# A change to a kernel

A Trainium2 kernel in Tile for eight cores. Each change is traced through the code before it is run; then its result is given, and at the end why.

## The inputs

From the reference program:

~~~python
D_MODEL = 1024
BATCH = 1
SEQ = 256
DEPTH = 2
D_MIX = D_MODEL
D_MLSTM = D_MIX // 2
D_SB = D_MIX - D_MLSTM
H_MLSTM = 4
DH_MLSTM = D_MLSTM // H_MLSTM
H_SB = 8
DH_SB = D_SB // H_SB
CONV_K = 4
MLSTM_CHUNK = 64
SB_BLOCK = 128
P_IN = 4 * D_MLSTM + 2 * H_MLSTM + 3 * D_SB
D_FF_DENSE = 2752
N_EXPERTS = 8
TOP_K = 2
D_FF_EXPERT = 3584
N_DENSE_LAYERS = (DEPTH + 1) // 2
N_MOE_LAYERS = DEPTH // 2
EPS = 1e-6
M_INIT = -1e30
kernel_name = 'hybrid_mlstm_stickbreak_moe'
_drawn_inputs = setup_float32
def setup_float32(seed: int = 0) -> dict:
    key = jax.random.key(0)
    ks = jax.random.split(key, 20)
    f32 = jnp.float32
    nrm = lambda k, shape, fan_in: jax.random.normal(k, shape, f32) * (fan_in ** -0.5)
    return {
        'x': jax.random.normal(ks[0], (BATCH, SEQ, D_MODEL), f32),
        'norm_mix_g': 1.0 + 0.02 * jax.random.normal(ks[1], (DEPTH, D_MODEL), f32),
        'w_in': nrm(ks[2], (DEPTH, D_MODEL, P_IN), D_MODEL),
        'b_igate': 0.1 * jax.random.normal(ks[3], (DEPTH, H_MLSTM), f32),
        'b_fgate': 3.0 + 3.0 * jax.random.uniform(ks[4], (DEPTH, H_MLSTM), f32),
        'conv_w': nrm(ks[5], (DEPTH, CONV_K, 2 * D_MLSTM), CONV_K),
        'conv_b': 0.02 * jax.random.normal(ks[6], (DEPTH, 2 * D_MLSTM), f32),
        'g_mlstm': 1.0 + 0.02 * jax.random.normal(ks[7], (DEPTH, D_MLSTM), f32),
        'g_sb': 1.0 + 0.02 * jax.random.normal(ks[8], (DEPTH, D_SB), f32),
        'w_out': nrm(ks[9], (DEPTH, D_MIX, D_MODEL), D_MIX),
        'norm_ffn_g': 1.0 + 0.02 * jax.random.normal(ks[10], (DEPTH, D_MODEL), f32),
        'ffn_w_gate': nrm(ks[11], (N_DENSE_LAYERS, D_MODEL, D_FF_DENSE), D_MODEL),
        'ffn_w_up': nrm(ks[12], (N_DENSE_LAYERS, D_MODEL, D_FF_DENSE), D_MODEL),
        'ffn_w_down': nrm(ks[13], (N_DENSE_LAYERS, D_FF_DENSE, D_MODEL), D_FF_DENSE),
        'w_router': nrm(ks[14], (N_MOE_LAYERS, D_MODEL, N_EXPERTS), D_MODEL),
        'moe_w_gate': nrm(ks[15], (N_MOE_LAYERS, N_EXPERTS, D_MODEL, D_FF_EXPERT), D_MODEL),
        'moe_w_up': nrm(ks[16], (N_MOE_LAYERS, N_EXPERTS, D_MODEL, D_FF_EXPERT), D_MODEL),
        'moe_w_down': nrm(ks[17], (N_MOE_LAYERS, N_EXPERTS, D_FF_EXPERT, D_MODEL), D_FF_EXPERT),
        'norm_final_g': 1.0 + 0.02 * jax.random.normal(ks[18], (D_MODEL,), f32),
    }
def setup_float32(seed=0):
    import zlib
    import numpy as np
    out = dict(_drawn_inputs(seed))
    spreads = {}
    factors = {'b_igate': 38.205,
     'conv_b': 3.439,
     'g_mlstm': 2.902,
     'norm_final_g': 8.381,
     'g_sb': 3.972,
     'norm_ffn_g': 3.289}
    for name, (base, spread) in spreads.items():
        noise = np.random.default_rng([zlib.crc32(name.encode()), seed]).standard_normal(out[name].shape)
        drawn = base * np.exp(spread * noise) if base else spread * noise
        out[name] = __import__('jax').numpy.asarray(drawn.astype(out[name].dtype))
    for name, factor in factors.items():
        out[name] = (out[name] * factor).astype(out[name].dtype)
    return out
def setup_inputs():
    return {k: jnp.asarray(v).astype(jnp.bfloat16) for k, v in setup_float32(0).items()}
~~~

## The kernel

This version passes the check below. Parts that the changes do not touch are left out, as marked.

~~~python
import math
from concourse import bass, mybir
from concourse.masks import make_identity
from concourse.kernels.custom_comms.mesh import tile_mesh_allgather_device, tile_mesh_alltoall_device
G = [list(range(8))]
C3 = ("core_a", "core_b", "hbm")
AF = mybir.ActivationFunctionType
ALU = mybir.AluOpType
BF = mybir.dt.bfloat16
F32 = mybir.dt.float32
EPS = 1e-6
SILU = "silu_and_others"
LNEXP = "natural_log_exp_and_others"
NEG = -1e30
WARM = 12
NW = 704
FFT = [(0, 128), (128, 128), (256, 88)]
SLOTS = 128
def input_shard_spec():
    return {
        "w_out": (None, None, C3),
        "ffn_w_gate": (None, None, C3),
        "ffn_w_up": (None, None, C3),
        "ffn_w_down": (None, C3, None),
        "moe_w_gate": (None, C3, None, None),
        "moe_w_up": (None, C3, None, None),
        "moe_w_down": (None, C3, None, None),
    }
def kernel(tc, ins, outs):
    nc = tc.nc
    V, S, PE, GP = nc.vector, nc.scalar, nc.tensor, nc.gpsimd
# ... lines 32 to 37 left out
    P, W, PSP = [p.__enter__() for p in pools]
    def ps(shape=(128, 512), dt=F32, tag="ps", bufs=4):
        return PSP.tile(list(shape), dt, name="ps", tag=tag, bufs=bufs)
    cnt = [0]
    def wt(shape, dt, name, bufs=1):
        return W.tile(list(shape), dt, name=name, tag=name, bufs=bufs)
    def allgather(o, i, pat="R p f -> S p R f"):
        tile_mesh_allgather_device(tc, o, i, pat, replica_groups=G)
    def gather2(*items):
        with tc.collective(replica_groups=G, shared_outs=[o[:] for o, _, _ in items], sems=len(items)) as cc:
            for sem, (o, i, pat) in zip(cc.sems, items):
                cc.remote_dma_broadcast_einops(o[:], i[:], remote_sem=sem, repeat=pat)
            for sem, (o, i, pat) in zip(cc.sems, items):
                cc.wait_inc(sem, 16, acquire=[o[:]])
    def gate(d, g, why="pace"):
        tc.add_manual_dep(
            d.ins, g.ins.name, mybir.DependencyInfo(mybir.DependencyClass.Sync, mybir.DependencyReason.DATA), reason=why
        )
    epsc = P.tile([128, 1], F32, name="epsc")
    V.memset(epsc[:], EPS)
    lneps = P.tile([128, 1], F32, name="lneps")
    V.memset(lneps[:], math.log(EPS))
    def rsq(o, i, eps=True):
        if eps:
            S.activation(o, i, AF.Ln, bias=epsc[0 : o.shape[0], :])
        else:
            S.activation(o, i, AF.Ln)
        return S.activation(o, o, AF.Exp, scale=-0.5)
    def tt(o, a, b, op):
        V.tensor_tensor(o, a, b, op)
    spid = nc.sync.partition_id()
    vpid = nc.vector.partition_id()
    iden = P.tile([128, 128], BF, name="iden")
    make_identity(nc, iden[:])
    blk = [None] * 14
    NB = 4
    NEXT = [0]
    def load_part3(b, w, after=None):
        c = slice(512 * (b % 7), 512 * (b % 7) + 512)
        if w < 2:
            t = P.tile([128, 8, 512], BF, name="mg", tag=("mg", "mu")[w], bufs=NB)
            src = ins[("moe_w_gate", "moe_w_up")[w]][0, 0, :, c].rearrange("(k p) n -> p k n", p=128)
        else:
            t = P.tile([128, 4, 1024], BF, name="md", tag="md", bufs=NB)
            src = ins["moe_w_down"][0, 0, c, :].rearrange("(k p) n -> p k n", p=128)
        h = t.shape[1] // 2
        for a in (0, h):
            d = nc.sync.dma_start(out=t[:, a : a + h], in_=src[:, a : a + h])
            if after is not None:
                gate(d, after)
        if w == 0:
            blk[b] = []
        blk[b].append(t)
    def load_next(n, after=None):
        for _ in range(n):
            load_part3(*divmod(NEXT[0], 3), after)
            NEXT[0] += 1
    L0cm = tc.sbuf_pool(name="l0", bufs=1, side="right")
    L0 = L0cm.__enter__()
    def load_win(wi, l, eng, pid, after=None, part=None):
        w = ins["w_in"]
        def col(off, n):
            return w[l, :, bass.ds(off, n)].rearrange("(k p) n -> p k n", p=128)
        m = pid // 2
        def one(dst, off, n):
            d = eng.dma_start(out=wi[:, :, dst : dst + n], in_=col(off, n))
            if after is not None:
                gate(d, after)
        if part != 1:
            one(448, pid * 64 + 2056, 64)
            one(512, pid * 64 + 2568, 64)
            d = eng.dma_start(out=ifg[:, l], in_=w[l, :, 2048:2056].rearrange("(k p) n -> p k n", p=128))
            if after is not None:
                gate(d, after)
# ... lines 112 to 120 left out
    ifg = P.tile([128, 2, 8, 8], BF, name="ifg")
    xt = L0.tile([128, 2, 1024], BF, name="xt", tag="xt")
    for t in range(2):
        nc.sync.dma_start(out=xt[:, t, :], in_=ins["x"][0, t * 128 : (t + 1) * 128, :])
    NROW = 24
    rows = L0.tile([NROW, 128], BF, name="rows")
    GP.memset(rows[:], 0.0)
    smallb = P.tile([128, 16], BF, name="smallb")
    small = P.tile([128, NROW + 16], F32, name="small")
    rowb = P.tile([1, 2, 2, 128], BF, name="rowb")
    V.memset(smallb[:], 0.0)
    nrow = [0]
    def rload(src, n, w=128, o=0):
        c = nrow[0]
        nrow[0] += n
        nc.sync.dma_start(out=rows[c : c + n, o : o + w], in_=src)
        return c
    rows0 = L0.tile([8, 128], BF, name="rows0")
    nc.sync.dma_start(out=rows0[:], in_=ins["norm_mix_g"][0, :].rearrange("(k p) -> k p", p=128))
    wi0 = L0.tile([128, 8, NW], BF, name="wi0")
    wi1 = P.tile([128, 8, NW], BF, name="wi1")
# ... lines 142 to 144 left out
    load_win(wi0, 0, nc.sync, spid, part=0)
# ... lines 146 to 155 left out
    load_win(wi0, 0, nc.sync, spid, part=1)
# ... lines 157 to 162 left out
    def load_gfb(after):
        gfb = M.tile([128, 256], BF, name="gfb")
        for q in range(4):
            d = nc.sync.dma_start(
                out=gfb[32 * q : 32 * q + 32, :],
                in_=ins["norm_final_g"][256 * q : 256 * q + 256].rearrange("(o f) -> o f", o=1).to_broadcast([32, 256]),
            )
            gate(d, after)
        return gfb
    def load_wout(l, pool, after=None):
        t = pool.tile([128, 8, 128], BF, name=f"wo{l}")
        for h in range(2):
            d = nc.sync.dma_start(
                out=t[64 - 64 * h : 128 - 64 * h],
                in_=ins["w_out"][l, 512 * h : 512 * h + 512, :].rearrange("(r p) n -> p r n", p=64),
            )
            if after is not None:
                gate(d, after)
        return t
    wo = [load_wout(0, L0), None]
    fg = L0.tile([128, 8, 344], BF, name="fg")
    fu = L0.tile([128, 8, 344], BF, name="fu")
    fd = L0.tile([128, 3, 1024], BF, name="fd")
# ... lines 186 to 190 left out
    def tri(name, dt, fill_in, fill_out, pat, cm, op):
        t = P.tile([128, 128], dt, name=name)
        GP.memset(t[:], fill_in)
        GP.affine_select(out=t[:], in_=t[:], compare_op=op, fill=fill_out, base=0, pattern=[[pat, 128]], channel_multiplier=cm)
        return t
# ... lines 196 to 198 left out
    neg1 = P.tile([128, 128], F32, name="neg1")
    V.memset(neg1[:], -1.0)
    onef = P.tile([128, 128], F32, name="onef")
    V.memset(onef[:], 1.0)
    zerof = P.tile([64, 256], F32, name="zerof")
    V.memset(zerof[:], 0.0)
    inv1k = P.tile([128, 128], F32, name="inv1k")
    V.memset(inv1k[:], 1.0 / 1024)
    oneb = P.tile([128, 256], BF, name="oneb")
    V.memset(oneb[:], 1.0)
    mean_s = P.tile([64, 128], BF, name="mean_s")
    V.memset(mean_s[:, 0:64], 1.0 / 64)
    V.memset(mean_s[:, 64:128], 0.0)
    mean_m = P.tile([128, 128], BF, name="mean_m")
    V.memset(mean_m[:, 0:64], 0.0)
    V.memset(mean_m[:, 64:128], 1.0 / 128)
    half1 = P.tile([1, 128], BF, name="half1")
    V.memset(half1[:, 0:64], 0.0)
    V.memset(half1[:, 64:128], 1.0)
    epsh = P.tile([128, 1], F32, name="epsh")
    V.memset(epsh[0:64], EPS)
    V.memset(epsh[64:128], 0.0)
    lno = P.tile([128, 256], F32, name="lno")
    V.memset(lno[0:64], 0.0)
    tri_pos = iota_i = selb = sel17 = fsum = None
    def late_constants():
        nonlocal tri_pos, iota_i, selb, sel17, fsum
        tri_pos = tri("tri_pos", BF, 1.0, 0.0, 1, -1, ALU.is_gt)
        iota_i = P.tile([128, 128], F32, name="iota_i")
        GP.iota(iota_i[:], pattern=[[1, 128]], base=0, channel_multiplier=0, allow_small_or_imprecise_dtypes=True)
        selm = P.tile([128, 32], F32, name="selm")
        V.tensor_reduce(selm[:, 0:16], iden[:].rearrange("p (r j) -> p j r", j=16), mybir.AxisListType.X, ALU.add)
        V.memset(selm[:, 16:32], 0.0)
        selb = P.tile([128, 2, 32], BF, name="selb")
        V.memset(selb[:], 0.0)
        for t in range(2):
            V.tensor_copy(selb[:, t, 16 * t : 16 * t + 16], selm[:, 0:16])
        sel17 = P.tile([128, 17], F32, name="sel17")
        V.tensor_copy(sel17[:, 0:16], selm[:, 0:16])
        V.tensor_copy(sel17[:, 16:17], selm[:, bass.ds(vpid, 1)])
        fsum = P.tile([128, 128], F32, name="fsum")
        for a in range(4):
            for b in range(4):
                V.tensor_scalar(
                    fsum[32 * a : 32 * a + 32, 32 * b : 32 * b + 32], iden[32 * a : 32 * a + 32, 32 * a : 32 * a + 32],
                    1.0 / 1024, None, ALU.mult,
                )
    def gate_cols(l, wi):
        for j, c in enumerate((576, 608)):
            V.tensor_copy(wi[:, :, c : c + 1], ifg[:, l, :, bass.ds(vpid // 2 + 4 * j, 1)])
    def sc(c, p0=0, p1=128):
        return small[p0:p1, c : c + 1]
    g0 = P.tile([128, 8], F32, name="g0")
    pt = ps((128, 256), BF)
    PE.transpose(pt[:, 0:8], rows0[:], iden[0:8, 0:8])
    V.tensor_copy(g0[:], pt[:, 0:8])
    ss = wt([128, 2], F32, "ss")
    rstd_t = wt([128, 2], F32, "rstd_t", 2)
    rstd_b = wt([128, 256], F32, "rstd_b", 2)
    sqx = L0.tile([128, 1024], BF, name="sqx", tag="act")
    xg = L0.tile([128, 8, 256], BF, name="xg", tag="xg")
    S.activation(sqx[:], xt[:, 0, :], AF.Square, accum_out=ss[:, 0:1])
    for k in range(8):
        pt = ps((128, 256), BF)
        for t in range(2):
            PE.transpose(pt[:, 128 * t : 128 * t + 128], xt[:, t, 128 * k : 128 * k + 128], iden[:])
        if k == 3:
            S.activation(sqx[:], xt[:, 1, :], AF.Square, accum_out=ss[:, 1:2])
        if k in (2, 4, 6):
            S.activation(xg[:, k, :], pt[:], AF.Copy, scale=g0[:, k : k + 1])
        else:
            V.tensor_scalar(xg[:, k, :], pt[:], g0[:, k : k + 1], None, ALU.mult)
    S.activation(rstd_t[:], ss[:], AF.Ln, scale=1.0 / 1024, bias=epsc[:])
    S.activation(rstd_t[:], rstd_t[:], AF.Exp, scale=-0.5)
    pb = ps()
    for t in range(2):
        dg = wt([128, 128], F32, "dg", 2)
        V.tensor_scalar(dg[:], iden[:], rstd_t[:, t : t + 1], None, ALU.mult)
        PE.matmul(pb[:, 128 * t : 128 * t + 128], lhsT=onef[:, 0:128], rhs=dg[:], start=True, stop=True)
    V.tensor_copy(rstd_b[:], pb[:, 0:256])
    gate_cols(0, wi0)
    def small_columns():
        pt = ps((128, 256), BF)
        PE.transpose(pt[:, 0:NROW], rows[:], iden[0:NROW, 0:NROW])
        V.tensor_copy(small[:, 0:NROW], pt[:, 0:NROW])
        V.tensor_copy(small[:, NROW : NROW + 16], smallb[:])
    cdiag = [[[None] * 4 for _ in range(2)] for _ in range(2)]
    cds = [L0.tile([128, 8, 128], BF, name="cd0"), P.tile([128, 8, 128], BF, name="cd1")]
    def conv_diag(l, eng):
        for j in range(2):
            for t in range(4):
                eng.tensor_scalar(cds[l][:, j * 4 + t, :], iden[:], sc(c_cw[l][j] + t), None, ALU.mult)
                cdiag[l][j][t] = cds[l][:, j * 4 + t, :]
    xo = L0.tile([128, 2, 128], BF, name="xo")
    V.tensor_copy(xo[:], xt[:, :, bass.ds(vpid * 128, 128)])
    hT = wt([128, 256], F32, "hT", 2)
    pt = ps((128, 256), BF)
    for t in range(2):
        PE.transpose(pt[:, 128 * t : 128 * t + 128], xo[:, t, :], iden[:])
    V.tensor_copy(hT[:], pt[:])
    rw = P.tile([128, 16], F32, name="rw")
    rwq = P.tile([128, 16], BF, name="rwq")
    def order(inst, after):
        tc.add_manual_dep(
            inst.ins, after.ins.name, mybir.DependencyInfo(mybir.DependencyClass.NoSync, mybir.DependencyReason.SCHED_ONLY),
            reason="table",
        )
        return inst
    def warm(src, n):
        pw = ps(tag="warm", bufs=1)
        for _ in range(n):
            PE.matmul(pw[:, 0:256], lhsT=iden[:], rhs=src[:, 0:256], start=True, stop=True)
    def norm_send(h, gcol):
        hg = wt([128, 256], BF, "hg")
        V.tensor_scalar(hg[:], h[:], gcol, None, ALU.mult)
        sq = wt([128, 256], BF, "sqh")
        S.activation(sq[:], h[:], AF.Square)
        pq = ps()
        PE.matmul(pq[0:1, 0:256], lhsT=oneb[:, 0:1], rhs=sq[:], start=True, stop=True)
        sqr = wt([1, 256], F32, "sqr")
        V.tensor_copy(sqr[:], pq[0:1, 0:256])
        hga = wt([128, 8, 256], BF, "gath", 2)
        part = wt([8, 256], F32, "part")
        gather2((hga, hg, "R p f -> S p R f"), (part, sqr, "R p f -> S (R p) f"))
        warm(hg, WARM)
        def stats(need_rt=True):
            pb = ps()
            PE.matmul(pb[:, 0:256], lhsT=inv1k[0:8, :], rhs=part[:], start=True, stop=True)
            rb = wt([128, 256], F32, "rstd_b", 2)
            last = rsq(rb[:], pb[:, 0:256])
            if not need_rt:
                return rb, last
            p2 = ps()
            for t in range(2):
                PE.matmul(p2[:, t : t + 1], lhsT=part[:, 128 * t : 128 * t + 128], rhs=inv1k[0:8, 0:1], start=True, stop=True)
            rt = wt([128, 2], F32, "rstd_t", 2)
            rsq(rt[:], p2[:, 0:2])
            return rb, rt
        return hga, stats
    def mixer(l, wi, xr, stats):
        def proj(o, c0, n):
            for k in range(8):
                m = PE.matmul(o, lhsT=wi[:, k, c0 : c0 + n], rhs=xr[:, k, :], start=(k == 0), stop=(k == 7))
            return m
        def acc(o, w, x, start=False, stop=False):
            PE.matmul(o, lhsT=w, rhs=x, start=start, stop=stop, skip_group_check=True)
        H0, H1, F = slice(0, 64), slice(64, 128), slice(32, 33)
# ... lines 346 to 369 left out
        S.activation(fa[F], oif[F], AF.Abs, bias=bfc)
        S.activation(fa[F], fa[F], AF.Exp, scale=-1.0)
        S.activation(fa[F], fa[F], AF.Ln, bias=1.0)
        mn = wt([33, 256], F32, "mn")
        V.tensor_scalar(mn[F], oif[F], bfc, 0.0, ALU.add, ALU.min)
        z = ps()
        acc(z[:, 0:128], iden[:], mask_strict[:], start=True)
        acc(z[:, 256:384], iden[:], mask_strict[:])
        acc(z[:, 0:256], sbk[:, 0:128], sbq[:])
# ... lines 379 to 389 left out
        pc = ps()
# ... lines 391 to 394 left out
        Fr = wt([1, 256], F32, "Fr")
        V.tensor_tensor_scan(Fr[:], mn[F], zerof[F], 0.0, ALU.add, ALU.add)
        S.activation(lno[H1], oif[H1], AF.Exp, scale=-1.0)
        S.activation(lno[H1], lno[H1], AF.Ln, bias=1.0)
        sp = wt([128, 384], F32, "sp")
        V.scalar_tensor_tensor(sp[:], z[:, 0:384], 0.0, za[:], ALU.max, ALU.add)
        pv = ps()
        def values(t):
            for k in range(8):
                PE.matmul(
                    pv[:, 256 * t : 256 * t + 192], lhsT=xr[:, k, 128 * t : 128 * t + 128], rhs=wi[:, k, 256:448],
                    start=(k == 0), stop=(k == 7),
                )
# ... lines 408 to 411 left out
        ec = wt([128, 512], F32, "ec")
# ... lines 413 to 417 left out
        Gr = wt([1, 256], F32, "Gr")
        V.tensor_tensor_scan(Gr[:], ar[:], ar[:], -3.0e38, ALU.max, ALU.max)
        values(1)
        vm = wt([128, 2, 192], BF, "vm")
        aT = wt([128, 384], BF, "aT")
        S.activation(aT[:], z[:, 0:384], AF.Exp)
        qk = wt([128, 512], BF, "qk")
        tt(qk[:], pc[:], ec[:], ALU.mult)
# ... lines 426 to 435 left out
        wd = wt([128, 384], F32, "wd")
        S.activation(wd[:, 0:256], pd[:, 0:256], AF.Exp, bias=ac[:, 0:1])
        S.activation(wd[:, 256:384], pd[:, 256:384], AF.Exp, bias=ac[:, 1:2])
        for t in range(2):
            S.activation(vm[:, t, :], pv[:, 256 * t : 256 * t + 192], AF.Copy, scale=rt[:, t : t + 1])
        pS = ps()
        PE.matmul(pS[:, 0:256], lhsT=qk[:, 256:384], rhs=qk[:, 0:256], start=True, stop=True)
        PE.matmul(pS[:, 256:384], lhsT=qk[:, 384:512], rhs=qk[:, 128:256], start=True, stop=True)
        sw = wt([128, 384], BF, "sw")
        V.scalar_tensor_tensor(sw[:], pS[:, 0:384], 128.0 ** -0.5, wd[:], ALU.mult, ALU.mult)
        nm = wt([1, 256], F32, "nm")
        tt(nm[:], Fr[:], Gr[:], ALU.add)
        em = wt([1, 256], F32, "em")
        S.activation(em[:], nm[:], AF.Exp, scale=-2.0, bias=lneps[0:1])
        pn = ps()
        PE.matmul(pn[H0, 0:256], lhsT=vm[:, 0, 128:192], rhs=aT[:, 0:256], start=True, stop=False, skip_group_check=True)
        PE.matmul(pn[H0, 128:256], lhsT=vm[:, 1, 128:192], rhs=aT[:, 256:384], start=False, stop=True, skip_group_check=True)
        sqs = wt([64, 256], BF, "sqs")
        S.activation(sqs[:], pn[H0, 0:256], AF.Square)
# ... lines 455 to 458 left out
        PE.matmul(pnf[:, 0:256], lhsT=vm[:, 0, 0:128], rhs=sw[:, 0:256], start=True, stop=False)
        PE.matmul(pnf[:, 128:256], lhsT=vm[:, 1, 0:128], rhs=sw[:, 256:384], start=False, stop=True)
        d2 = wt([1, 256], F32, "d2")
        S.activation(d2[:], pden[0:1, 0:256], AF.Square, scale=EPS ** 0.5)
        sqn = wt([128, 256], BF, "sqn")
        S.activation(sqn[:], pnf[:, 0:256], AF.Square)
        PE.matmul(pn[H1, 0:256], lhsT=vm[:, 0, 64:128], rhs=sw[:, 0:256], start=True, stop=False, skip_group_check=True)
        PE.matmul(pn[H1, 128:256], lhsT=vm[:, 1, 64:128], rhs=sw[:, 256:384], start=False, stop=True, skip_group_check=True)
        d2b = wt([1, 256], BF, "d2b")
        tt(d2b[:], d2[:], em[:], ALU.max)
        pm = ps()
        PE.matmul(pm[:, 0:256], lhsT=mean_s[0:64, :], rhs=sqs[:], start=True, stop=False)
        PE.matmul(pm[:, 0:256], lhsT=mean_m[:], rhs=sqn[:], start=False, stop=False)
        PE.matmul(pm[:, 0:256], lhsT=half1[:], rhs=d2b[:], start=False, stop=True)
        warm(sqn, WARM)
        dd = wt([128, 256], F32, "dd")
# ... lines 475 to 477 left out
        mixed = wt([128, 256], BF, "mixed")
        V.scalar_tensor_tensor(mixed[:], pn[:, 0:256], sc(c_g + l), dd[:], ALU.mult, ALU.mult)
        return mixed
    def out_proj(l, mixed, h):
        mx = wt([128, 8, 256], BF, "gath", 2)
        allgather(mx[:], mixed[:])
        warm(mixed, WARM)
        po = ps()
        for r in range(8):
            PE.matmul(po[:, 0:256], lhsT=wo[l][:, r, :], rhs=mx[:, r, :], start=(r == 0), stop=(r == 7))
        hn = wt([128, 256], F32, "hT", 2)
        tt(hn[:], po[:, 0:256], h[:], ALU.add)
        return hn
    with tc.manual_schedule(engines={mybir.EngineType.PE, mybir.EngineType.Activation, mybir.EngineType.DVE}):
        mixed = mixer(0, wi0, xg, lambda: (rstd_b, rstd_t))
# ... lines 493 to 499 left out
    hga, stats = norm_send(h, sc(c_gffn))
    act = L0.tile([128, 3, 256], BF, name="act", tag="act")
# ... lines 502 to 513 left out
        last = order(S.activation(t1[0:n], t1[0:n], AF.Silu), last)
# ... lines 515 to 518 left out
    snd = L0.tile([128, 8, 256], BF, name="snd", tag="xt")
    rcv = L0.tile([128, 8, 256], BF, name="rcv", tag="xg")
# ... lines 521 to 532 left out
    tile_mesh_alltoall_device(tc, rcv[:], snd[:], replica_groups=G)
    pr = ps()
    for r in range(8):
        PE.matmul(pr[:, 0:256], lhsT=iden[:], rhs=rcv[:, r, :], start=(r == 0), stop=(r == 7))
    hn = wt([128, 256], F32, "hT", 2)
    tt(hn[:], pr[:, 0:256], h[:], ALU.add)
    h = hn
    hga, stats = norm_send(h, sc(c_gmix + 1))
    L0cm.__exit__(None, None, None)
    Mcm = tc.sbuf_pool(name="moe", bufs=1, side="right")
    M = Mcm.__enter__()
    with tc.manual_schedule(engines={mybir.EngineType.PE, mybir.EngineType.Activation, mybir.EngineType.DVE}):
        mixed = mixer(1, wi1, hga, stats)
    h = out_proj(1, mixed, h)
    def mt(shape, dt, name, bufs=1, tag=None):
        return M.tile(list(shape), dt, name=name, tag=tag or name, bufs=bufs)
    sq = mt([128, 256], BF, "sqh")
    S.activation(sq[:], h[:], AF.Square)
    hb = mt([128, 2, 256], BF, "hb")
# ... lines 552 to 560 left out
    pt = ps((128, 512), BF)
# ... lines 562 to 567 left out
    hta = mt([128, 8, 256], BF, "hta", tag="hr")
    gather2((part, plr, "R p f -> S (R p) f"), (hta, ht, "R p f -> S p R f"))
    warm(hb[:, 0], WARM)
    hz = mt([128, 2, 1024], BF, "hz")
# ... lines 572 to 581 left out
    r2t = mt([128, 2], F32, "r2t")
    S.activation(r2t[:], plg[:, 0:64].rearrange("p (a b) -> p a b", a=2)[:, :, 8], AF.Ln, scale=1.0 / 1024, bias=epsc[:])
    S.activation(r2t[:], r2t[:], AF.Exp, scale=-0.5)
    m8 = mt([128, 2, 8], F32, "m8")
    for t in range(2):
# ... lines 587 to 589 left out
    mskb = mt([128, 2], BF, "mskb")
    V.tensor_copy(mskb[:], msk[:])
    pp = ps()
    PE.matmul(pp[:, 0:2], lhsT=tri_pos[:], rhs=mskb[:], start=True, stop=False, skip_group_check=True)
    PE.matmul(pp[:, 1:2], lhsT=oneb[:, 0:128], rhs=mskb[:, 0:1], start=False, stop=True, skip_group_check=True)
    pos = mt([128, 2], F32, "pos")
    V.tensor_copy(pos[:], pp[:, 0:2])
    yt = mt([128, 2, 8, 128], BF, "yt")
    hv = hta[:].rearrange("p r (t f) -> p r t f", t=2)
    for t in range(2):
        for hf in range(2):
            o, i = yt[:, t, 4 * hf : 4 * hf + 4], hv[:, 4 * hf : 4 * hf + 4, t, :]
            if t:
                last = S.activation(o, i, AF.Copy, scale=r2t[:, t : t + 1])
            else:
                V.tensor_scalar(o, i, r2t[:, t : t + 1], None, ALU.mult)
    comb = mt([128, 2], F32, "comb")
    def combine():
        dl = mt([128, 2, 2], F32, "dl")
        tt(dl[:, 0, :], m8[:, :, 1], m8[:, :, 0], ALU.subtract)
        tt(dl[:, 1, :], lg[:, :, 16], m8[:, :, 0], ALU.subtract)
        for i in range(2):
            tt(dl[:, i, :], dl[:, i, :], r2t[:], ALU.mult)
        last = S.activation(dl[:], dl[:], AF.Exp)
        V.tensor_scalar(dl[:, 0, :], dl[:, 0, :], 1.0, None, ALU.add)
        V.reciprocal(dl[:, 0, :], dl[:, 0, :])
        tt(comb[:], dl[:, 1, :], dl[:, 0, :], ALU.mult)
        tt(comb[:], comb[:], msk[:], ALU.mult)
        return last
    def dispatch(ps_, ysel, pct):
        Pm = mt([128, 2, 128], BF, "Pm")
        Pc = mt([128, 2, 128], BF, "Pc")
        for t in range(2):
            V.tensor_scalar(Pm[:, t, :], iota_i[:], ps_[:, t : t + 1], msk[:, t : t + 1], ALU.is_equal, ALU.mult)
        for q in range(2):
            pg = ps()
            for k in range(4):
                for t in range(2):
                    PE.matmul(pg[:, 128 * k : 128 * k + 128], lhsT=yt[:, t, 4 * q + k, :], rhs=Pm[:, t, :], start=(t == 0), stop=(t == 1))
            o = ysel[:, 4 * q : 4 * q + 4, :]
            (S.copy if q else V.tensor_copy)(o, pg[:].rearrange("p (k s) -> p k s", k=4))
        for t in range(2):
            V.tensor_scalar(Pc[:, t, :], iota_i[:], ps_[:, t : t + 1], comb[:, t : t + 1], ALU.is_equal, ALU.mult)
        pt = ps((128, 256), BF)
        for t in range(2):
            PE.transpose(pt[:, 128 * t : 128 * t + 128], Pc[:, t, :], iden[:])
        V.tensor_copy(pct[:].rearrange("p (t s i) -> p t s i", t=2, i=16), pt[:].rearrange("p (s t i) -> p t s i", t=2, i=16))
    def hidden(g, u, f0, ysel, last=None):
        pg = ps()
        for i in range(2):
            c = slice(128 * (f0 + i), 128 * (f0 + i) + 128)
            for c0, w in ((0, g), (256, u)):
                for k in range(8):
                    PE.matmul(pg[:, c0 + 128 * i : c0 + 128 * i + 128], lhsT=w[:, k, c], rhs=ysel[:, k, :], start=(k == 0), stop=(k == 7))
        sg = mt([128, 256], F32, "sg", 2)
        act = S.activation(sg[:], pg[:, 0:256], AF.Silu)
        if last is not None:
            order(act, last)
        ma = mt([128, 256], BF, "ma", 2)
        tt(ma[:], sg[:], pg[:, 256:512], ALU.mult)
        return ma, act
    def experts(first, ysel, last):
        pdn = [ps(tag="acc", bufs=2) for _ in range(2)]
        for b in range(7):
            if first + b >= 4:
                for i in range(3):
                    load_part3(first + b, i)
            g, u, d = blk[first + b]
            for f2 in range(2):
                ma, last = hidden(g, u, 2 * f2, ysel, last)
                for i in range(2):
                    f4 = 2 * f2 + i
                    for hf in range(2):
                        PE.matmul(
                            pdn[hf][:], lhsT=ma[:, 128 * i : 128 * i + 128], rhs=d[:, f4, 512 * hf : 512 * hf + 512],
                            start=(b == 0 and f4 == 0), stop=(b == 6 and f4 == 3),
                        )
        yo = mt([128, 1024], BF, "yo")
        V.tensor_copy(yo[:, 0:512], pdn[0][:])
        last = order(S.copy(yo[:, 512:1024], pdn[1][:]), last)
        return yo, last
    ysel = mt([128, 8, 128], BF, "ysel")
    pct = mt([128, 256], BF, "pct")
    last = order(combine(), last)
    dispatch(pos, ysel, pct)
    pcn = ps()
    PE.matmul(pcn[0:1, 0:2], lhsT=oneb[:, 0:1], rhs=mskb[:], start=True, stop=True)
    cf = mt([1, 2], F32, "cf")
    V.tensor_copy(cf[:], pcn[0:1, 0:2])
    tt(cf[:, 0:1], cf[:, 0:1], cf[:, 1:2], ALU.add)
    ci = mt([1, 1], mybir.dt.int32, "ci")
    V.tensor_copy(ci[:], cf[:, 0:1])
    count = nc.values_load(ci[0:1, 0:1], min_val=0, max_val=256, skip_runtime_bounds_check_because="a count of 256 tokens")
    last = order(S.preload_act_table_set(SILU), last)
    yo, last = experts(0, ysel, last)
    s2 = mt([128, 2, 1024], BF, "s2")
    r2 = mt([128, 2, 1024], BF, "r2", tag="hr")
    for t in range(2):
        for hf in range(2):
# ... lines 689 to 692 left out
    with tc.If(count > SLOTS):
        pos2 = mt([128, 2], F32, "pos2")
        V.tensor_scalar(pos2[:], pos[:], -1.0 * SLOTS, None, ALU.add)
        ysel2 = mt([128, 8, 128], BF, "ysel")
        pct2 = mt([128, 256], BF, "pct")
        dispatch(pos2, ysel2, pct2)
        acc = mt([128, 1024], F32, "acc")
        V.memset(acc[:], 0.0)
        with tc.For_i(0, 14, 1) as it:
            g = P.tile([128, 8, 256], BF, name="g2", tag="mg", bufs=NB)
            u = P.tile([128, 8, 256], BF, name="u2", tag="mu", bufs=NB)
            d = P.tile([128, 2, 1024], BF, name="d2", tag="md", bufs=NB)
# ... lines 705 to 722 left out
    tick = mt([1, 1], BF, "tick")
    order(S.preload_act_table_set(LNEXP), S.copy(tick[:], s2[0:1, 0, 0:1]))
# ... lines 725 to 746 left out
    Mcm.__exit__(None, None, None)
# ... lines 748 to 750 left out
~~~

## The check

Each version is built for the chip and then run in the instruction-level simulator with its race detector on. The run must end, and the outputs must be finite and agree with the reference within bounds. A version can fail by a data race, a semaphore race, a deadlock, NaN or inf, wrong values, a read of memory that it has not written, or a refusal by the build. The simulator fills memory that was never written with NaN and refuses most reads of bytes that still belong to an earlier tile. Tile gives a tile its slot at its first write; tiles of one tag take their slots in the order in which the code first writes them, while other ready work may be reordered; a deadlock over slots is found when the kernel is built.

## Change 1, to the kernel above

~~~diff
--- before.py
+++ after.py
@@ -12,7 +12,6 @@
 SILU = "silu_and_others"
 LNEXP = "natural_log_exp_and_others"
 NEG = -1e30
-WARM = 12
 NW = 704
 FFT = [(0, 128), (128, 128), (256, 88)]
 SLOTS = 128
@@ -43,6 +42,8 @@
         return W.tile(list(shape), dt, name=name, tag=name, bufs=bufs)
     def allgather(o, i, pat="R p f -> S p R f"):
         tile_mesh_allgather_device(tc, o, i, pat, replica_groups=G)
+    manual = tc.manual_schedule(engines={mybir.EngineType.PE, mybir.EngineType.Activation, mybir.EngineType.DVE})
+    manual.__enter__()
     def gather2(*items):
         with tc.collective(replica_groups=G, shared_outs=[o[:] for o, _, _ in items], sems=len(items)) as cc:
             for sem, (o, i, pat) in zip(cc.sems, items):
@@ -67,9 +68,11 @@
         V.tensor_tensor(o, a, b, op)
     spid = nc.sync.partition_id()
     vpid = nc.vector.partition_id()
+    wide = P.tile([128, 256], BF, name="wide")
+    V.memset(wide[:], 0.0)
     iden = P.tile([128, 128], BF, name="iden")
     make_identity(nc, iden[:])
-    blk = [None] * 14
+    blk = [None] * 7
     NB = 4
     NEXT = [0]
     def load_part3(b, w, after=None):
@@ -106,9 +109,6 @@
         if part != 1:
             one(448, pid * 64 + 2056, 64)
             one(512, pid * 64 + 2568, 64)
-            d = eng.dma_start(out=ifg[:, l], in_=w[l, :, 2048:2056].rearrange("(k p) n -> p k n", p=128))
-            if after is not None:
-                gate(d, after)
             one(640, pid * 64 + 1536, 64)
         if part == 0:
             return
@@ -135,6 +135,8 @@
         nrow[0] += n
         nc.sync.dma_start(out=rows[c : c + n, o : o + w], in_=src)
         return c
+    for l in range(2):
+        nc.sync.dma_start(out=ifg[:, l], in_=ins["w_in"][l, :, 2048:2056].rearrange("(k p) n -> p k n", p=128))
     rows0 = L0.tile([8, 128], BF, name="rows0")
     nc.sync.dma_start(out=rows0[:], in_=ins["norm_mix_g"][0, :].rearrange("(k p) -> k p", p=128))
     wi0 = L0.tile([128, 8, NW], BF, name="wi0")
@@ -248,6 +250,11 @@
             V.tensor_copy(wi[:, :, c : c + 1], ifg[:, l, :, bass.ds(vpid // 2 + 4 * j, 1)])
     def sc(c, p0=0, p1=128):
         return small[p0:p1, c : c + 1]
+    def warm(src, n=1):
+        pw = ps(tag="warm", bufs=1)
+        for _ in range(n):
+            PE.matmul(pw[:, 0:256], lhsT=iden[:], rhs=src[:, 0:256], start=True, stop=True)
+    warm(wide, 8)
     g0 = P.tile([128, 8], F32, name="g0")
     pt = ps((128, 256), BF)
     PE.transpose(pt[:, 0:8], rows0[:], iden[0:8, 0:8])
@@ -257,25 +264,31 @@
     rstd_b = wt([128, 256], F32, "rstd_b", 2)
     sqx = L0.tile([128, 1024], BF, name="sqx", tag="act")
     xg = L0.tile([128, 8, 256], BF, name="xg", tag="xg")
-    S.activation(sqx[:], xt[:, 0, :], AF.Square, accum_out=ss[:, 0:1])
+    xo = L0.tile([128, 2, 128], BF, name="xo")
+    hT = wt([128, 256], F32, "hT", 2)
+    for t in range(2):
+        S.activation(sqx[:], xt[:, t, :], AF.Square, accum_out=ss[:, t : t + 1])
+    S.activation(rstd_t[:], ss[:], AF.Ln, scale=1.0 / 1024, bias=epsc[:])
+    S.activation(rstd_t[:], rstd_t[:], AF.Exp, scale=-0.5)
     for k in range(8):
         pt = ps((128, 256), BF)
         for t in range(2):
             PE.transpose(pt[:, 128 * t : 128 * t + 128], xt[:, t, 128 * k : 128 * k + 128], iden[:])
-        if k == 3:
-            S.activation(sqx[:], xt[:, 1, :], AF.Square, accum_out=ss[:, 1:2])
-        if k in (2, 4, 6):
+        if k in (5, 7):
             S.activation(xg[:, k, :], pt[:], AF.Copy, scale=g0[:, k : k + 1])
         else:
             V.tensor_scalar(xg[:, k, :], pt[:], g0[:, k : k + 1], None, ALU.mult)
-    S.activation(rstd_t[:], ss[:], AF.Ln, scale=1.0 / 1024, bias=epsc[:])
-    S.activation(rstd_t[:], rstd_t[:], AF.Exp, scale=-0.5)
     pb = ps()
     for t in range(2):
         dg = wt([128, 128], F32, "dg", 2)
         V.tensor_scalar(dg[:], iden[:], rstd_t[:, t : t + 1], None, ALU.mult)
         PE.matmul(pb[:, 128 * t : 128 * t + 128], lhsT=onef[:, 0:128], rhs=dg[:], start=True, stop=True)
     V.tensor_copy(rstd_b[:], pb[:, 0:256])
+    V.tensor_copy(xo[:], xt[:, :, bass.ds(vpid * 128, 128)])
+    pt = ps((128, 256), BF)
+    for t in range(2):
+        PE.transpose(pt[:, 128 * t : 128 * t + 128], xo[:, t, :], iden[:])
+    V.tensor_copy(hT[:], pt[:])
     gate_cols(0, wi0)
     def small_columns():
         pt = ps((128, 256), BF)
@@ -289,13 +302,6 @@
             for t in range(4):
                 eng.tensor_scalar(cds[l][:, j * 4 + t, :], iden[:], sc(c_cw[l][j] + t), None, ALU.mult)
                 cdiag[l][j][t] = cds[l][:, j * 4 + t, :]
-    xo = L0.tile([128, 2, 128], BF, name="xo")
-    V.tensor_copy(xo[:], xt[:, :, bass.ds(vpid * 128, 128)])
-    hT = wt([128, 256], F32, "hT", 2)
-    pt = ps((128, 256), BF)
-    for t in range(2):
-        PE.transpose(pt[:, 128 * t : 128 * t + 128], xo[:, t, :], iden[:])
-    V.tensor_copy(hT[:], pt[:])
     rw = P.tile([128, 16], F32, name="rw")
     rwq = P.tile([128, 16], BF, name="rwq")
     def order(inst, after):
@@ -304,10 +310,6 @@
             reason="table",
         )
         return inst
-    def warm(src, n):
-        pw = ps(tag="warm", bufs=1)
-        for _ in range(n):
-            PE.matmul(pw[:, 0:256], lhsT=iden[:], rhs=src[:, 0:256], start=True, stop=True)
     def norm_send(h, gcol):
         hg = wt([128, 256], BF, "hg")
         V.tensor_scalar(hg[:], h[:], gcol, None, ALU.mult)
@@ -320,15 +322,15 @@
         hga = wt([128, 8, 256], BF, "gath", 2)
         part = wt([8, 256], F32, "part")
         gather2((hga, hg, "R p f -> S p R f"), (part, sqr, "R p f -> S (R p) f"))
-        warm(hg, WARM)
+        warm(hg, 15)
         def stats(need_rt=True):
-            pb = ps()
+            pb = ps(tag="acc", bufs=2)
             PE.matmul(pb[:, 0:256], lhsT=inv1k[0:8, :], rhs=part[:], start=True, stop=True)
             rb = wt([128, 256], F32, "rstd_b", 2)
             last = rsq(rb[:], pb[:, 0:256])
             if not need_rt:
                 return rb, last
-            p2 = ps()
+            p2 = ps(tag="acc", bufs=2)
             for t in range(2):
                 PE.matmul(p2[:, t : t + 1], lhsT=part[:, 128 * t : 128 * t + 128], rhs=inv1k[0:8, 0:1], start=True, stop=True)
             rt = wt([128, 2], F32, "rstd_t", 2)
@@ -372,7 +374,7 @@
         S.activation(fa[F], fa[F], AF.Ln, bias=1.0)
         mn = wt([33, 256], F32, "mn")
         V.tensor_scalar(mn[F], oif[F], bfc, 0.0, ALU.add, ALU.min)
-        z = ps()
+        z = ps(tag="z", bufs=1)
         acc(z[:, 0:128], iden[:], mask_strict[:], start=True)
         acc(z[:, 256:384], iden[:], mask_strict[:])
         acc(z[:, 0:256], sbk[:, 0:128], sbq[:])
@@ -417,12 +419,6 @@
         V.scalar_tensor_tensor(ar[:], oif[0:1], bic, Fr[:], ALU.add, ALU.subtract)
         Gr = wt([1, 256], F32, "Gr")
         V.tensor_tensor_scan(Gr[:], ar[:], ar[:], -3.0e38, ALU.max, ALU.max)
-        values(1)
-        vm = wt([128, 2, 192], BF, "vm")
-        aT = wt([128, 384], BF, "aT")
-        S.activation(aT[:], z[:, 0:384], AF.Exp)
-        qk = wt([128, 512], BF, "qk")
-        tt(qk[:], pc[:], ec[:], ALU.mult)
         pac = ps()
         for t in range(2):
             PE.matmul(pac[:, t : t + 1], lhsT=ar[:, 128 * t : 128 * t + 128], rhs=onef[0:1, 0:1], start=True, stop=True)
@@ -433,35 +429,41 @@
         acc(pd[:, 256:384], neg1[0:1, :], Gr[:, 128:256], stop=True)
         ac = wt([128, 2], F32, "ac")
         V.tensor_copy(ac[:], pac[:, 0:2])
+        nm = wt([1, 256], F32, "nm")
+        tt(nm[:], Fr[:], Gr[:], ALU.add)
+        values(1)
+        vm = wt([128, 2, 192], BF, "vm")
         wd = wt([128, 384], F32, "wd")
         S.activation(wd[:, 0:256], pd[:, 0:256], AF.Exp, bias=ac[:, 0:1])
         S.activation(wd[:, 256:384], pd[:, 256:384], AF.Exp, bias=ac[:, 1:2])
         for t in range(2):
             S.activation(vm[:, t, :], pv[:, 256 * t : 256 * t + 192], AF.Copy, scale=rt[:, t : t + 1])
+        qk = wt([128, 512], BF, "qk")
+        tt(qk[:], pc[:], ec[:], ALU.mult)
+        aT = wt([128, 384], BF, "aT")
+        S.activation(aT[:], z[:, 0:384], AF.Exp)
+        em = wt([1, 256], F32, "em")
+        S.activation(em[:], nm[:], AF.Exp, scale=-2.0, bias=lneps[0:1])
         pS = ps()
         PE.matmul(pS[:, 0:256], lhsT=qk[:, 256:384], rhs=qk[:, 0:256], start=True, stop=True)
         PE.matmul(pS[:, 256:384], lhsT=qk[:, 384:512], rhs=qk[:, 128:256], start=True, stop=True)
         sw = wt([128, 384], BF, "sw")
         V.scalar_tensor_tensor(sw[:], pS[:, 0:384], 128.0 ** -0.5, wd[:], ALU.mult, ALU.mult)
-        nm = wt([1, 256], F32, "nm")
-        tt(nm[:], Fr[:], Gr[:], ALU.add)
-        em = wt([1, 256], F32, "em")
-        S.activation(em[:], nm[:], AF.Exp, scale=-2.0, bias=lneps[0:1])
         pn = ps()
-        PE.matmul(pn[H0, 0:256], lhsT=vm[:, 0, 128:192], rhs=aT[:, 0:256], start=True, stop=False, skip_group_check=True)
-        PE.matmul(pn[H0, 128:256], lhsT=vm[:, 1, 128:192], rhs=aT[:, 256:384], start=False, stop=True, skip_group_check=True)
-        sqs = wt([64, 256], BF, "sqs")
-        S.activation(sqs[:], pn[H0, 0:256], AF.Square)
         pden = ps()
         PE.matmul(pden[0:1, 0:256], lhsT=oneb[:, 0:1], rhs=sw[:, 0:256], start=True, stop=False)
         PE.matmul(pden[0:1, 128:256], lhsT=oneb[:, 0:1], rhs=sw[:, 256:384], start=False, stop=True)
         pnf = ps()
         PE.matmul(pnf[:, 0:256], lhsT=vm[:, 0, 0:128], rhs=sw[:, 0:256], start=True, stop=False)
         PE.matmul(pnf[:, 128:256], lhsT=vm[:, 1, 0:128], rhs=sw[:, 256:384], start=False, stop=True)
+        PE.matmul(pn[H0, 0:256], lhsT=vm[:, 0, 128:192], rhs=aT[:, 0:256], start=True, stop=False, skip_group_check=True)
+        PE.matmul(pn[H0, 128:256], lhsT=vm[:, 1, 128:192], rhs=aT[:, 256:384], start=False, stop=True, skip_group_check=True)
         d2 = wt([1, 256], F32, "d2")
         S.activation(d2[:], pden[0:1, 0:256], AF.Square, scale=EPS ** 0.5)
         sqn = wt([128, 256], BF, "sqn")
         S.activation(sqn[:], pnf[:, 0:256], AF.Square)
+        sqs = wt([64, 256], BF, "sqs")
+        S.activation(sqs[:], pn[H0, 0:256], AF.Square)
         PE.matmul(pn[H1, 0:256], lhsT=vm[:, 0, 64:128], rhs=sw[:, 0:256], start=True, stop=False, skip_group_check=True)
         PE.matmul(pn[H1, 128:256], lhsT=vm[:, 1, 64:128], rhs=sw[:, 256:384], start=False, stop=True, skip_group_check=True)
         d2b = wt([1, 256], BF, "d2b")
@@ -470,26 +472,26 @@
         PE.matmul(pm[:, 0:256], lhsT=mean_s[0:64, :], rhs=sqs[:], start=True, stop=False)
         PE.matmul(pm[:, 0:256], lhsT=mean_m[:], rhs=sqn[:], start=False, stop=False)
         PE.matmul(pm[:, 0:256], lhsT=half1[:], rhs=d2b[:], start=False, stop=True)
-        warm(sqn, WARM)
+        warm(sqn, 15)
         dd = wt([128, 256], F32, "dd")
         S.activation(dd[:], pm[:, 0:256], AF.Ln, bias=epsh[:])
         V.scalar_tensor_tensor(dd[:], dd[:], -0.5, lno[:], ALU.mult, ALU.subtract)
         S.activation(dd[:], dd[:], AF.Exp)
         mixed = wt([128, 256], BF, "mixed")
         V.scalar_tensor_tensor(mixed[:], pn[:, 0:256], sc(c_g + l), dd[:], ALU.mult, ALU.mult)
+        warm(mixed, 18)
         return mixed
     def out_proj(l, mixed, h):
         mx = wt([128, 8, 256], BF, "gath", 2)
         allgather(mx[:], mixed[:])
-        warm(mixed, WARM)
         po = ps()
         for r in range(8):
             PE.matmul(po[:, 0:256], lhsT=wo[l][:, r, :], rhs=mx[:, r, :], start=(r == 0), stop=(r == 7))
+        warm(mx[:, 0], 7)
         hn = wt([128, 256], F32, "hT", 2)
         tt(hn[:], po[:, 0:256], h[:], ALU.add)
         return hn
-    with tc.manual_schedule(engines={mybir.EngineType.PE, mybir.EngineType.Activation, mybir.EngineType.DVE}):
-        mixed = mixer(0, wi0, xg, lambda: (rstd_b, rstd_t))
+    mixed = mixer(0, wi0, xg, lambda: (rstd_b, rstd_t))
     late_constants()
     h = out_proj(0, mixed, hT)
     conv_diag(1, GP)
@@ -530,19 +532,20 @@
             S.copy(snd[:, 2 * r2 : 2 * r2 + 2, :], pd[:].rearrange("p (a b) -> p a b", a=2))
         else:
             V.tensor_copy(snd[:, 2 * r2 : 2 * r2 + 2, :], pd[:].rearrange("p (a b) -> p a b", a=2))
+    warm(fd[:, 0], 20)
     tile_mesh_alltoall_device(tc, rcv[:], snd[:], replica_groups=G)
     pr = ps()
     for r in range(8):
         PE.matmul(pr[:, 0:256], lhsT=iden[:], rhs=rcv[:, r, :], start=(r == 0), stop=(r == 7))
     hn = wt([128, 256], F32, "hT", 2)
+    warm(rcv[:, 0], 7)
     tt(hn[:], pr[:, 0:256], h[:], ALU.add)
     h = hn
     hga, stats = norm_send(h, sc(c_gmix + 1))
     L0cm.__exit__(None, None, None)
     Mcm = tc.sbuf_pool(name="moe", bufs=1, side="right")
     M = Mcm.__enter__()
-    with tc.manual_schedule(engines={mybir.EngineType.PE, mybir.EngineType.Activation, mybir.EngineType.DVE}):
-        mixed = mixer(1, wi1, hga, stats)
+    mixed = mixer(1, wi1, hga, stats)
     h = out_proj(1, mixed, h)
     def mt(shape, dt, name, bufs=1, tag=None):
         return M.tile(list(shape), dt, name=name, tag=tag or name, bufs=bufs)
@@ -567,7 +570,7 @@
     part = mt([128, 256], F32, "lpart")
     hta = mt([128, 8, 256], BF, "hta", tag="hr")
     gather2((part, plr, "R p f -> S (R p) f"), (hta, ht, "R p f -> S p R f"))
-    warm(hb[:, 0], WARM)
+    warm(hb[:, 0], 10)
     hz = mt([128, 2, 1024], BF, "hz")
     GP.memset(hz[:], 0.0)
     V.tensor_copy(hz[:, :, bass.ds(vpid * 128, 128)], pt[:, 256:512].rearrange("p (t f) -> p t f", t=2))
@@ -582,6 +585,7 @@
     r2t = mt([128, 2], F32, "r2t")
     S.activation(r2t[:], plg[:, 0:64].rearrange("p (a b) -> p a b", a=2)[:, :, 8], AF.Ln, scale=1.0 / 1024, bias=epsc[:])
     S.activation(r2t[:], r2t[:], AF.Exp, scale=-0.5)
+    warm(hb[:, 0], 6)
     m8 = mt([128, 2, 8], F32, "m8")
     for t in range(2):
         V.max(m8[:, t, :], lg[:, t, 0:8])
@@ -592,17 +596,19 @@
     pp = ps()
     PE.matmul(pp[:, 0:2], lhsT=tri_pos[:], rhs=mskb[:], start=True, stop=False, skip_group_check=True)
     PE.matmul(pp[:, 1:2], lhsT=oneb[:, 0:128], rhs=mskb[:, 0:1], start=False, stop=True, skip_group_check=True)
+    warm(hb[:, 0], 6)
+    yt = mt([128, 2, 8, 128], BF, "yt")
+    hv = hta[:].rearrange("p r (t f) -> p r t f", t=2)
+    def scale_tokens(t, hf):
+        o, i = yt[:, t, 4 * hf : 4 * hf + 4], hv[:, 4 * hf : 4 * hf + 4, t, :]
+        if t:
+            return V.tensor_scalar(o, i, r2t[:, t : t + 1], None, ALU.mult)
+        return S.activation(o, i, AF.Copy, scale=r2t[:, t : t + 1])
+    scale_tokens(0, 0)
+    scale_tokens(1, 0)
+    last = scale_tokens(0, 1)
     pos = mt([128, 2], F32, "pos")
     V.tensor_copy(pos[:], pp[:, 0:2])
-    yt = mt([128, 2, 8, 128], BF, "yt")
-    hv = hta[:].rearrange("p r (t f) -> p r t f", t=2)
-    for t in range(2):
-        for hf in range(2):
-            o, i = yt[:, t, 4 * hf : 4 * hf + 4], hv[:, 4 * hf : 4 * hf + 4, t, :]
-            if t:
-                last = S.activation(o, i, AF.Copy, scale=r2t[:, t : t + 1])
-            else:
-                V.tensor_scalar(o, i, r2t[:, t : t + 1], None, ALU.mult)
     comb = mt([128, 2], F32, "comb")
     def combine():
         dl = mt([128, 2, 2], F32, "dl")
@@ -616,11 +622,12 @@
         tt(comb[:], dl[:, 1, :], dl[:, 0, :], ALU.mult)
         tt(comb[:], comb[:], msk[:], ALU.mult)
         return last
-    def dispatch(ps_, ysel, pct):
+    def dispatch(ps_, ysel, first):
         Pm = mt([128, 2, 128], BF, "Pm")
-        Pc = mt([128, 2, 128], BF, "Pc")
         for t in range(2):
             V.tensor_scalar(Pm[:, t, :], iota_i[:], ps_[:, t : t + 1], msk[:, t : t + 1], ALU.is_equal, ALU.mult)
+        if first:
+            scale_tokens(1, 1)
         for q in range(2):
             pg = ps()
             for k in range(4):
@@ -628,6 +635,8 @@
                     PE.matmul(pg[:, 128 * k : 128 * k + 128], lhsT=yt[:, t, 4 * q + k, :], rhs=Pm[:, t, :], start=(t == 0), stop=(t == 1))
             o = ysel[:, 4 * q : 4 * q + 4, :]
             (S.copy if q else V.tensor_copy)(o, pg[:].rearrange("p (k s) -> p k s", k=4))
+    def scatter_matrix(ps_, pct):
+        Pc = mt([128, 2, 128], BF, "Pc")
         for t in range(2):
             V.tensor_scalar(Pc[:, t, :], iota_i[:], ps_[:, t : t + 1], comb[:, t : t + 1], ALU.is_equal, ALU.mult)
         pt = ps((128, 256), BF)
@@ -648,40 +657,53 @@
         ma = mt([128, 256], BF, "ma", 2)
         tt(ma[:], sg[:], pg[:, 256:512], ALU.mult)
         return ma, act
-    def experts(first, ysel, last):
+    def experts(ysel, last):
         pdn = [ps(tag="acc", bufs=2) for _ in range(2)]
-        for b in range(7):
-            if first + b >= 4:
+        count = None
+        def down(f2, ma, hfs=(0, 1)):
+            for hf in hfs:
+                for i in range(2):
+                    f4 = 2 * (f2 % 2) + i
+                    PE.matmul(
+                        pdn[hf][:], lhsT=ma[:, 128 * i : 128 * i + 128], rhs=blk[f2 // 2][2][:, f4, 512 * hf : 512 * hf + 512],
+                        start=(f2 == 0 and i == 0), stop=(f2 == 13 and i == 1),
+                    )
+        prev = None
+        for f2 in range(14):
+            b = f2 // 2
+            if f2 % 2 == 0 and b >= 4:
                 for i in range(3):
-                    load_part3(first + b, i)
-            g, u, d = blk[first + b]
-            for f2 in range(2):
-                ma, last = hidden(g, u, 2 * f2, ysel, last)
-                for i in range(2):
-                    f4 = 2 * f2 + i
-                    for hf in range(2):
-                        PE.matmul(
-                            pdn[hf][:], lhsT=ma[:, 128 * i : 128 * i + 128], rhs=d[:, f4, 512 * hf : 512 * hf + 512],
-                            start=(b == 0 and f4 == 0), stop=(b == 6 and f4 == 3),
-                        )
+                    load_part3(b, i)
+            ma, last = hidden(blk[b][0], blk[b][1], 2 * (f2 % 2), ysel, last)
+            if f2 == 0:
+                count = after_first()
+            else:
+                down(f2 - 1, prev)
+            prev = ma
         yo = mt([128, 1024], BF, "yo")
+        down(13, prev, (0,))
         V.tensor_copy(yo[:, 0:512], pdn[0][:])
+        down(13, prev, (1,))
         last = order(S.copy(yo[:, 512:1024], pdn[1][:]), last)
-        return yo, last
+        return yo, last, count
     ysel = mt([128, 8, 128], BF, "ysel")
     pct = mt([128, 256], BF, "pct")
-    last = order(combine(), last)
-    dispatch(pos, ysel, pct)
-    pcn = ps()
-    PE.matmul(pcn[0:1, 0:2], lhsT=oneb[:, 0:1], rhs=mskb[:], start=True, stop=True)
-    cf = mt([1, 2], F32, "cf")
-    V.tensor_copy(cf[:], pcn[0:1, 0:2])
-    tt(cf[:, 0:1], cf[:, 0:1], cf[:, 1:2], ALU.add)
-    ci = mt([1, 1], mybir.dt.int32, "ci")
-    V.tensor_copy(ci[:], cf[:, 0:1])
-    count = nc.values_load(ci[0:1, 0:1], min_val=0, max_val=256, skip_runtime_bounds_check_because="a count of 256 tokens")
+    dispatch(pos, ysel, True)
+    last = combine()
     last = order(S.preload_act_table_set(SILU), last)
-    yo, last = experts(0, ysel, last)
+    def count_tokens():
+        pcn = ps()
+        PE.matmul(pcn[0:1, 0:2], lhsT=oneb[:, 0:1], rhs=mskb[:], start=True, stop=True)
+        cf = mt([1, 2], F32, "cf")
+        V.tensor_copy(cf[:], pcn[0:1, 0:2])
+        tt(cf[:, 0:1], cf[:, 0:1], cf[:, 1:2], ALU.add)
+        ci = mt([1, 1], mybir.dt.int32, "ci")
+        V.tensor_copy(ci[:], cf[:, 0:1])
+        return nc.values_load(ci[0:1, 0:1], min_val=0, max_val=256, skip_runtime_bounds_check_because="a count of 256 tokens")
+    def after_first():
+        scatter_matrix(pos, pct)
+        return count_tokens()
+    yo, last, count = experts(ysel, last)
     s2 = mt([128, 2, 1024], BF, "s2")
     r2 = mt([128, 2, 1024], BF, "r2", tag="hr")
     for t in range(2):
@@ -695,7 +717,8 @@
         V.tensor_scalar(pos2[:], pos[:], -1.0 * SLOTS, None, ALU.add)
         ysel2 = mt([128, 8, 128], BF, "ysel")
         pct2 = mt([128, 256], BF, "pct")
-        dispatch(pos2, ysel2, pct2)
+        dispatch(pos2, ysel2, False)
+        scatter_matrix(pos2, pct2)
         acc = mt([128, 1024], F32, "acc")
         V.memset(acc[:], 0.0)
         with tc.For_i(0, 14, 1) as it:
@@ -721,7 +744,8 @@
                 o = s2[:, t, 512 * hf : 512 * hf + 512]
                 tt(o, po[:], o, ALU.add)
     tick = mt([1, 1], BF, "tick")
-    order(S.preload_act_table_set(LNEXP), S.copy(tick[:], s2[0:1, 0, 0:1]))
+    last = S.copy(tick[:], s2[0:1, 0, 0:1])
+    order(S.preload_act_table_set(LNEXP), last)
     tile_mesh_alltoall_device(tc, r2[:], s2[:], "R (S p) t f -> S (R p) t f", replica_groups=G)
     pf = ps()
     for q in range(4):
@@ -744,6 +768,7 @@
     for q in range(4):
         dst = out[0, :, 256 * q : 256 * q + 256].rearrange("(r p) f -> p r f", p=32)
         (nc.sync if q % 2 else nc.scalar).dma_start(out=dst, in_=fin[32 * q : 32 * q + 32, :, :])
+    manual.__exit__(None, None, None)
     Mcm.__exit__(None, None, None)
     for p in reversed(pools):
         p.__exit__(None, None, None)
~~~

### Trace

1. The hunks, in order.
- `WARM` goes; counts become literals.
- `manual` is entered before the setup and left just before `Mcm`; the two inner `manual_schedule` blocks go.
- `wide` (P, 512 B a partition) is added; `blk` shrinks from 14 to 7.
- The `ifg` DMA leaves `load_win`; a loop over `l` replaces it.
- `warm` moves up and is called on `wide`.
- The two Square ops, the rstd ops, `xo` and `hT` move; fewer `xg` slices go to ScalarE.
- `stats` uses tag "acc"; `z` gets tag "z", one slot.
- In `mixer`, `values(1)`, `qk`, `aT`, `nm`, `em` and the `pn[H0]` group move.
- Extra `warm` calls read `mixed`, `mx`, `fd`, `rcv` and `hb`.
- The `yt` scaling is split and its engines are swapped; `dispatch` loses `Pc`/`pct` to `scatter_matrix`.
- `experts` is skewed by one trip; the token count moves into it; the `tick` lines are reworded.

2. PSUM space. The printed tags are "ps" with 4 banks, "warm" with 1, "acc" with 2 and "z" with 1. That is 8 banks of 2 KiB, or 16 KiB a partition, exactly the PSUM size the Trainium skill gives. No other tag is printed. `z[:, 0:384]` in F32 is 1536 B, so it fits its bank. In SBUF only `wide` is new and its growth is small.

3. Do the earliest reads have writers? `V.memset(wide[:], 0.0)` and `make_identity(nc, iden[:])` precede `warm(wide, 8)`. The slice `src[:, 0:256]` covers all of `wide`. `ifg = P.tile(...)` stands above the new loop, and both layers are loaded under the same name that `gate_cols` reads. The source columns 2048:2056 and the rearrangement are unchanged. The shared variable `l` is a parameter in every printed helper that uses it. Parts of `load_win` are left out, but its only printed `ifg` transfer is the removed one. These reads close.

4. Can program order on three engines at the start block itself? ScalarE does Square t=0, Square t=1, Ln and Exp, then `xg` slices 5 and 7. PE does the `g0` transpose, then eight pairs. The ninth "ps" tile, `pb`, needs the slot of `xg` trip 4 or another freed one; VectorE's trip 4 copy is earlier in its order. ScalarE's trip 5 copy waits for its own transposes only. `dg` waits for `rstd_t`, already earlier on ScalarE. `xo` is now filled before its transposes, and `hT` before `gate_cols`. Every awaited instruction stands earlier in the text, so there is no cycle here.

5. Mixer slots, the tightest place. Part of `mixer` is left out. The printed long-lived "ps" tiles around the move are `pc` and `pv`, with `z` outside the tag; `oif` may be another, since its allocation is hidden. Counting it, `oif`, `pc`, `pv` and `pac` make 4. `pd` then needs one slot: `oif` is last read in print by the `ar` instruction, written before `pac`, so its slot can come back. The delayed `qk` now holds `pc` past `pd`, giving `pc`, `pv`, `pac`, `pd`, again 4. Would the old `z` in "ps" have made a fifth? Yes, and the new tag removes it.

6. Next come `pS`, `pn`, `pden`, `pnf`. Before `pS`, `ac` has read `pac`, `wd` has read `pd`, the `vm` copies have read `pv`, and `qk` has read `pc`. All four are printed before the `pS` matmul. `pn = ps()` comes before `pden`, but its first write is after `pnf`'s; slots go by first write. The four need at most the tag's four slots, and `pS`, released by `sw`, leaves one free for `pm`. No later reader is needed.

7. Accumulation in the moved groups. `pn[H0]` covers partitions 0-63 and `pn[H1]` 64-127. The Trainium skill's PSUM page says a first matmul clears bits by bank and by 32-partition quadrant, so H1's start leaves H0's bits alone, and clearing never touches data. H0's second matmul on columns 128:256 still follows its first and adds. `values(1)` starts at column 256 of `pv`; its start clears the bits of the bank, but the earlier half is not meant to accumulate further once its group has ended. `sqs` reads H0 before PE writes H1; Tile serialises same-bank accesses of two engines within a tensor. This closes.

8. `stats` in "acc": `pb` and `p2` take the two slots, and `rsq` reads each. `pdn` needs both much later, after those reads. `warm` reuses one bank that only PE writes, and matmuls complete in program order per the Trainium skill. The new sources have the right width: `mx[:, 0]` and `rcv[:, 0]` are 256 wide, `fd[:, 0]` is 1024 wide with all 128 rows (`FFT` gives the first tile 128), and `hb[:, 0]` is 256. `rcv` and `mx` are already read just before by real matmuls.

9. Is every piece of `yt` written before `dispatch` reads it? (0,0), (1,0) and (0,1) precede it; `scale_tokens(1, 1)` runs under `first`, before either `pg` loop. For q=1 the reads of `yt[:, 1, 4:8]` thus follow it. The second dispatch passes False and reuses the full `yt`. `hta`'s slot goes to `r2`, whose printed first write is later.

10. `combine()` now follows `dispatch`, but `comb` is read only in `scatter_matrix`. Its Exp stands before `preload_act_table_set(SILU)`, and the Silu after, ordered on `last`. If `lg` is still in PSUM, it and two `pg` tiles are 3 banks. The copy inside `dispatch` needs no special set: the Trainium skill lists copy in every set.

11. `experts`, trips. f2=0: `hidden` makes ma0, then `after_first` makes `Pc`, `pct`, the count. PE's transposes wait for `Pc`, which follows ma0 on VectorE; ma0 waits on Silu and on matmuls already issued. f2=1: ma1 in slot 2, `down(0)` starts both banks on i=0. f2=2: ma2 needs ma0's slot, whose reader `down(0)` was emitted at f2=1. f2=7: ma7 needs ma5, read by `down(5)` at f2=6. f2=13: ma13, `down(12)`, then `down(13)` by halves; stop falls on i=1 of each bank. Each `pdn` bank gets 28 products, as before.

12. Weight slots with NB=4. At f2=8, block 4 needs block 0's "md", last read by `down(1)` at f2=2. At f2=12, block 6 needs block 2, whose last `down(5)` came at f2=6. `blk[f2 // 2]` reaches 6, within 7 entries. The initial loads are left out; `experts` needs blocks 0-3 exactly as before.

13. `count` is returned before `tc.If(count > SLOTS)`. `ci` is written by VectorE from `pcn`, after `mskb`. In the branch, `scatter_matrix(pos2, pct2)` writes `pct2` after `dispatch`; the arguments match. `after_first` is defined before `experts` is called. No printed use of `WARM` remains. Whether a manual schedule may enclose the branch is not settled by the printed lines.

14. Weighing: no certain fault is found. The riskiest access is the delayed `qk` read of `pc` under program order; `z = ps(tag="z", bufs=1)` keeps the tag at four. The residue is a hidden fifth live tile or a hidden tag, which would appear as a deadlock or a refusal. A pass is forecast.

Verdict before the run: it passes the check (chance of passing: 77 in 100).

### Result

The version passed the check.

## Why change 1 passed

A near version deadlocked:

~~~text
concourse.bass_interp.DeadlockException: Deadlock detected!
Core 0, ins I-1955, InstLoadActFuncSet from kernel.py::747 deadlocked waiting for instruction I-1956, InstTensorCopy from kernel.py::747 to start in instruction I-1955
Core 0, ins I-1956, InstTensorCopy from kernel.py::747 deadlocked waiting for instruction I-1955, InstLoadActFuncSet from kernel.py::747 to start in instruction I-1956
Core 0, ins I-1974, InstActivation from kernel.py::758 deadlocked waiting for instruction I-1956, InstTensorCopy from kernel.py::747 to start in instruction I-1974
[cut]
~~~

From that version to this one:

~~~diff
--- before.py
+++ after.py
@@ -325,5 +325,5 @@
         warm(hg, 15)
         def stats(need_rt=True):
-            pb = ps()
+            pb = ps(tag="acc", bufs=2)
             PE.matmul(pb[:, 0:256], lhsT=inv1k[0:8, :], rhs=part[:], start=True, stop=True)
             rb = wt([128, 256], F32, "rstd_b", 2)
@@ -331,5 +331,5 @@
             if not need_rt:
                 return rb, last
-            p2 = ps()
+            p2 = ps(tag="acc", bufs=2)
             for t in range(2):
                 PE.matmul(p2[:, t : t + 1], lhsT=part[:, 128 * t : 128 * t + 128], rhs=inv1k[0:8, 0:1], start=True, stop=True)
@@ -375,5 +375,5 @@
         mn = wt([33, 256], F32, "mn")
         V.tensor_scalar(mn[F], oif[F], bfc, 0.0, ALU.add, ALU.min)
-        z = ps()
+        z = ps(tag="z", bufs=1)
         acc(z[:, 0:128], iden[:], mask_strict[:], start=True)
         acc(z[:, 256:384], iden[:], mask_strict[:])
@@ -745,5 +745,6 @@
                 tt(o, po[:], o, ALU.add)
     tick = mt([1, 1], BF, "tick")
-    order(S.preload_act_table_set(LNEXP), S.copy(tick[:], s2[0:1, 0, 0:1]))
+    last = S.copy(tick[:], s2[0:1, 0, 0:1])
+    order(S.preload_act_table_set(LNEXP), last)
     tile_mesh_alltoall_device(tc, r2[:], s2[:], "R (S p) t f -> S (R p) t f", replica_groups=G)
     pf = ps()
~~~

The near version broke in the ScalarE tail. The outer `manual` block now holds ScalarE in program order to the end of the kernel. In the near version, `order(S.preload_act_table_set(LNEXP), S.copy(tick[:], s2[0:1, 0, 0:1]))` evaluates its arguments left to right, so the table load is written before the copy. `order` then makes the load depend on that copy. Program order says load then copy, and the added edge says copy then load.

The message shows that cycle: I-1955, `InstLoadActFuncSet`, waits for I-1956, `InstTensorCopy`, to start, and I-1956 waits for I-1955. I-1974 waits behind I-1956.

In the passing version `last = S.copy(tick[:], s2[0:1, 0, 0:1])` comes first and `order(S.preload_act_table_set(LNEXP), last)` second, so edge and program order agree. The original kernel also had the one-line form, but its printed manual blocks covered only the two mixer calls, which left the scheduler free to put the copy first.

The rule, from the code and the message: under a manual schedule like this one, which lists PE, ScalarE and VectorE, an edge from one instruction inside it to a later-written one inside it on the same listed engine is a deadlock.

The other differing hunks move `pb`, `p2` and `z` out of tag "ps". The near version's load and copy at line 747 wait only for each other, so with ScalarE held in order it had got past both mixers without them: they were not needed against a deadlock over slots there; no printed run shows what else they change.

On a chip. No chip run of this version is shown, and a pass in the simulator leaves that open.

The trace in hindsight. The forecast was right, but no step closed the risk that the near version shows. Step 1 passes the deciding edit off as "the `tick` lines are reworded", which is false: they reverse the order in which copy and table load are written. No later step returns to them. Step 14 names the `qk` read of `pc` as riskiest; the near run broke at the table load instead. Step 1 also calls the `warm` on `mixed` extra, but that call moved there from `out_proj`.

Step 4 says "`pb`, needs the slot of `xg` trip 4". With the `g0` tile first, `pb` is the tenth tile, so "The ninth "ps" tile" is wrong; and with four "ps" slots in a free pool it need not take the slot of trip k=4. The same step says that the trip 5 copy waits for "its own transposes only"; it also reads `g0`, which VectorE copies earlier.

Steps 5 and 10 guess at hidden lines (`oif`, `lg`). The fifth tile that step 5 fears from the old `z` was at most a wait, since the near version keeps `z` in "ps" and gets past both mixers. The pass settles the doubts of steps 13 and 14 for the simulator.

To carry over. When a change widens a manual schedule over more code, check each `order(...)` call on a covered engine: the instruction waited for must be created first, and arguments written inside one call are created left to right.
